# A change to a kernel

A Trainium2 kernel in raw Bass. Each change is traced through the code before it is run; then its result is given, and at the end why.

## The inputs

From the reference program:

~~~python
D_MODEL = 1024
BATCH = 1
SEQ = 512
DEPTH = 1
CHUNK = 64
N_MEM = 256
EPS = 1e-6
A_HEADS = 16
A_KV_HEADS = 2
A_HEAD_DIM = 64
A_GROUP = A_HEADS // A_KV_HEADS
WINDOW = 128
WIN_CHUNKS = WINDOW // CHUNK
KEY_SPAN = WIN_CHUNKS * CHUNK
REL_BUCKETS = 32
REL_MAX_DIST = WINDOW
X_HEADS = 4
X_HEAD_DIM = 128
POOL_WINDOWS = (2, 4, 8, 16)
POOL_GROUPS = len(POOL_WINDOWS)
POOL_GROUP_DIM = 128
POOL_WIDTH = POOL_GROUPS * POOL_GROUP_DIM
N_BRANCH = 3
D_FF = -(-8 * D_MODEL // 768) * 256
A_Q = A_HEADS * A_HEAD_DIM
A_KV = A_KV_HEADS * A_HEAD_DIM
X_Q = X_HEADS * X_HEAD_DIM
IN_COLS = A_Q + 2 * A_KV + X_Q + POOL_WIDTH + N_BRANCH * D_MODEL
kernel_name = "hybrid_swa_sink_pool_memxattn_block"
_drawn_inputs = setup_inputs
def setup_inputs(seed: int = 0) -> dict:
    key = jax.random.key(seed)
    ks = jax.random.split(key, 24)
    f32 = jnp.float32
    def nrm(k, shape, fan_in):
        return jax.random.normal(k, shape, f32) * (fan_in ** -0.5)
    def gain(k, shape):
        return jnp.ones(shape, f32) + 0.02 * jax.random.normal(k, shape, f32)
    L = DEPTH
    return {
        "x": jax.random.normal(ks[0], (BATCH, SEQ, D_MODEL), f32),
        "mem": jax.random.normal(ks[1], (BATCH, N_MEM, D_MODEL), f32),
        "norm_mix_pre": gain(ks[2], (L, D_MODEL)),
        "norm_mix_post": gain(ks[3], (L, D_MODEL)),
        "norm_mem": gain(ks[4], (L, D_MODEL)),
        "w_in": nrm(ks[5], (L, D_MODEL, IN_COLS), D_MODEL),
        "rel_bias": 0.1 * jax.random.normal(ks[6], (REL_BUCKETS, A_HEADS), f32),
        "attn_sinks": 0.5 * jax.random.normal(ks[7], (L, A_HEADS), f32),
        "w_mem_kv": nrm(ks[8], (L, D_MODEL, 2 * X_Q), D_MODEL),
        "w_pool_map": nrm(ks[9], (L, POOL_GROUPS, POOL_GROUP_DIM, POOL_GROUP_DIM), POOL_GROUP_DIM),
        "pool_scale": gain(ks[10], (L, POOL_WIDTH)),
        "w_branch_a": nrm(ks[11], (L, A_Q, D_MODEL), A_Q),
        "w_branch_x": nrm(ks[12], (L, X_Q, D_MODEL), X_Q),
        "w_branch_p": nrm(ks[13], (L, POOL_WIDTH, D_MODEL), POOL_WIDTH),
        "w_out": nrm(ks[14], (L, D_MODEL, D_MODEL), D_MODEL),
        "norm_ffn_pre": gain(ks[15], (L, D_MODEL)),
        "norm_ffn_post": gain(ks[16], (L, D_MODEL)),
        "w_ffn_gate": nrm(ks[17], (L, D_MODEL, D_FF), D_MODEL),
        "w_ffn_up": nrm(ks[18], (L, D_MODEL, D_FF), D_MODEL),
        "w_ffn_down": nrm(ks[19], (L, D_FF, D_MODEL), D_FF),
    }
def setup_inputs(seed=0):
    import zlib
    import numpy as np
    out = dict(_drawn_inputs(seed))
    spreads = {}
    factors = {'norm_mix_pre': 3.073,
     'norm_mix_post': 3.653,
     'norm_mem': 8.0,
     'rel_bias': 14.997,
     'attn_sinks': 64.0,
     'pool_scale': 9.841,
     'norm_ffn_pre': 3.447,
     'norm_ffn_post': 51.976}
    for name, (base, spread) in spreads.items():
        noise = np.random.default_rng([zlib.crc32(name.encode()), seed]).standard_normal(out[name].shape)
        drawn = base * np.exp(spread * noise) if base else spread * noise
        out[name] = __import__('jax').numpy.asarray(drawn.astype(out[name].dtype))
    for name, factor in factors.items():
        out[name] = (out[name] * factor).astype(out[name].dtype)
    return out
~~~

## The kernel

This version passes the check below. Parts that the changes do not touch are left out, as marked.

~~~python
import math
from contextlib import ExitStack
import numpy as np
import concourse.bass as bass
from concourse import mybir
F32 = mybir.dt.float32
F32R = mybir.dt.float32r
BF16 = mybir.dt.bfloat16
ALU = mybir.AluOpType
ACT = mybir.ActivationFunctionType
AX_X = mybir.AxisListType.X
P = 128
SEQ, D, N_MEM = 512, 1024, 256
TT, MT, KT = SEQ // P, N_MEM // P, D // P
CHUNK = 64
NC_ = SEQ // CHUNK
A_HEADS, HD, GROUPS = 16, 64, 2
# ... lines 18 to 32 left out
A_UNITS = GROUPS * NC_ // 2
# ... lines 34 to 41 left out
OPS = 7
# ... lines 43 to 49 left out
MEM_SUM = 9
MEM_TURNS = 12
# ... lines 52 to 59 stand in the diff
    exact = nb // 2
    large = exact + (np.log(np.maximum(n, 1) / exact) / np.log(KEYS / exact) * (nb - exact)).astype(np.int32)
# ... lines 62 to 91 left out
def encoder_block(nc, x, x_t, mem_t, g_mix_pre, g_mix_post, g_mem, w_in, rel_bias, sinks, w_mem_kv, w_pool_map,
# ... lines 93 to 96 left out
    tiles = [t for s in steps for t in s]
    tile_no = {t: n for n, t in enumerate(tiles)}
    step_end = np.cumsum([len(s) for s in steps]).tolist()
    at_stream = {g: n for n, g in enumerate(stream)}
    UNIT0 = steps.index([("q", 5)])
# ... lines 102 to 108 left out
    def ap(t, offset, pattern):
        return bass.AP(t.tensor, t.offset + offset, pattern)
    def row_bcast(v, n=D):
        return ap(v, 0, [[0, P], [1, n]])
    BASE = 16512
    def sb(name, kb, shape, dt=F32):
        return nc.alloc_sbuf_tensor_at(name, shape, dt, offset=BASE + int(kb * KB))
    raw = [sb(f"raw{i}", 8 * i, [P, 2, 1024]) for i in range(2)]
# ... lines 117 to 121 left out
    gates = sb("gates", 72, [P, 12, SEQ])
# ... lines 123 to 149 left out
    late_gates = sb("late_gates", 160, [P, 8, SEQ])
# ... lines 151 to 154 left out
    late_kept = {"U1": sb("late_U1", 204, [P, 2, 2 * P]), "U2": sb("late_U2", 200, [P, 2, 2 * P])}
    late_kept["U3"] = late_kept["U1"]
    late_t = {b: (sb(f"late_{b}", lo, [P, 4, 2 * P]), sb(f"late_{b}_hi", hi, [P, 4, 2 * P], F32R),
                  sb(f"late_{b}_lo", lo, [P, 4, 2 * P], F32R))
# ... lines 159 to 171 stand in the diff
    x1 = sb("x1", 128, [P, TT, D])
    g_post_b = sb("g_post_b", 144, [P, D])
    h2 = {}
    for i, b in enumerate(("B11", "B21", "B12", "B22")):
        h2[b] = [sb(f"{b}_{part}", 148 + 8 * i + 4 * m, [P, 4, 2 * P], F32R) for m, part in enumerate(("hi", "lo"))]
    for i, b in enumerate(("T1", "T2", "T3", "T4")):
        h2[b] = [sb(f"{b}_{part}", 40 + 8 * i + 4 * m, [P, 4, 2 * P], F32R) for m, part in enumerate(("hi", "lo"))]
# ... lines 179 to 181 left out
    plain = {b: sb(f"{b}_f32", 112 + 4 * i, [P, 4, 2 * P]) for i, b in enumerate(("B11", "B21", "B12", "B22"))}
    plain |= {b: sb(f"{b}_f32", 96 + 4 * i, [P, 4, 2 * P]) for i, b in enumerate(("T1", "T2", "T3", "T4"))}
    sums = [sb("sum_odd", 180, [P, 4, 2 * P]), sb("sum_even", 184, [P, 4, 2 * P])]
    op_at = [72, 76, 80, 16, 20, 24, 28]
    op_slot = [[sb(f"op{i}_{part}", a, [P, 4, 2 * P], F32R) for a, part in zip(at, ("hi", "lo"))]
               for i, at in enumerate(((72, 76), (80, 192), (16, 20), (24, 28)))]
    up_out, gate_out = sb("up_out", 32, [P, 2, SEQ]), sb("gate_out", 36, [P, 2, SEQ])
    kept = {u: sb(u, 196 + 2 * n, [P, 2, 2 * P]) for n, u in enumerate(("U1", "U2", "U3"))}
    y_post = [sb(f"y_post{i}", 32 + 4 * i, [P, D]) for i in range(2)]
    w_block = {b: sb(b, a, [P, BLOCK_K, 512]) for b, a in (("W11", 148), ("W21", 156), ("W22", 172), ("W12", 180))}
    s_sum = {b: sb(b, a, [P, BLOCK_K, 2 * P]) for b, a in (("S1", 188), ("S2", 164), ("S4", 168))}
# ... lines 193 to 226 left out
    denom = small("denom", [P, 8])
    inv_denom = small("inv_denom", [P, 8])
# ... lines 229 to 234 stand in the diff
    with ExitStack() as ctx:
        pair = [ctx.enter_context(nc.psum_tensor(f"pair{i}", [P, 2, SEQ], F32)) for i in range(4)]
# ... lines 237 to 258 left out
        def sem(name):
            return ctx.enter_context(nc.semaphore(name))
# ... lines 261 to 263 left out
        mem_first = sem("mem_first")
        row_in = [sem(f"row_in{k}") for k in range(KT)]
# ... lines 266 to 272 stand in the diff
        ones_ready = sem("ones_ready")
        pool_chain, vec_chain = sem("pool_chain"), sem("vec_chain")
        weights_hi, weights_split = sem("weights_hi"), sem("weights_split")
# ... lines 276 to 280 left out
        tile_full, tile_copied, tile_merged = sem("tile_full"), sem("tile_copied"), sem("tile_merged")
# ... lines 282 to 284 left out
        o_full, o_hi_done, o_split = sem("o_full"), sem("o_hi_done"), sem("o_split")
# ... lines 286 to 293 left out
        late_in = {b: sem(f"late_{b}_in") for b in ("A11", "A12", "A21", "A22")}
        late_sums, late_hi, late_split, late_done = (sem(n) for n in ("late_sums", "late_hi", "late_split", "late_done"))
# ... lines 296 to 304 stand in the diff
        s_made, t_made, blocks_hi, blocks_split, rows_done = (sem(n) for n in ("s_made", "t_made", "blocks_hi", "blocks_split", "rows_done"))
        u_copied, v_made, rows_added, filler_done = (sem(n) for n in ("u_copied", "v_made", "rows_added", "filler_done"))
# ... lines 307 to 349 left out
        def wait_split_free(eng, s):
            kind, n = stream[s]
            if kind == "step" and A0 <= n < A0 + 3:
                eng.wait_ge(late_done, OPS * len(LATE) - 2 + n - A0)
            elif kind == "step" and n >= 3:
                eng.wait_ge(tile_full, step_end[n - 3])
            elif kind == "out" and n == 0:
                eng.wait_ge(tile_merged, merged_no[tiles[-1]])
            elif kind == "out" and n == 1:
                eng.wait_ge(mrg_split, 4)
# ... lines 360 to 366 stand in the diff
            elif kind == "ffn" and n < 3:
                eng.wait_ge(br_done, 2 * OPS)
            elif kind == "ffn" and n == 3:
                eng.wait_ge(out_full, TT)
            elif kind == "down":
                i = n - K0
                if i == 0:
                    eng.wait_ge(blocks_out, 4 * PAIRS)
                elif i == 3:
                    eng.wait_ge(down_used, 1)
                else:
                    eng.wait_ge(blocks_split, block_number({1: 4, 2: 5, 4: BATCH + 4, 5: BATCH + 5}[i], 2))
# ... lines 379 to 397 left out
        def split_hi(eng, s):
            if s < KT:
                eng.wait_ge(row_in[s], 16)
            elif s % 2 == 0:
                eng.wait_ge(raw_in[s // 2 % 2], raw_count(s // 2))
            wait_split_free(eng, s)
            hi, src = split_at(s)[0], raw_view(s)
# ... lines 405 to 409 left out
        def split_lo(eng, s):
            hi, lo = split_at(s)
# ... lines 412 to 445 left out
        ROW_MOVES, SCALE_BANK = 38, 6
# ... lines 447 to 471 left out
        LATE_UP = at_stream[("step", A0)] // 2 % 2
# ... lines 473 to 488 left out
        block_ins = list(late_in.values())
        def br_token(name, hi):
            if name[0] == "T":
                return br_t[name][1 if hi else 2][:, :, :]
            k, t = 4 * (int(name[1]) - 1), 2 * P * (int(name[2]) - 1)
            return (oa_hi if hi else oa_lo)[:, k:k + 4, t:t + 2 * P]
        def br_part(v, b):
            j, half = (BRANCH[b // 4] + 2 * (b % 4 in (1, 2)), b % 4 in (1, 3))
# ... lines 497 to 502 stand in the diff
            return f[:, bass.ds(2 * j, 2), :]
        def h2_at(t, h, hi):
            return h2[f"B{h + 1}{t // 2 + 1}"][0 if hi else 1][:, :, P * (t % 2):P * (t % 2) + P]
        block = ctx.enter_context(nc.Block())
        @block.sync
        def _(sp):
            chunks = len(stream) // 2
            def load_half(c, h, signal, cols=slice(0, 1024)):
                src, dst = chunk_halves(stream[2 * c])[h], raw_of(c)[:, h, :]
                if c < KT // 2:
                    src, dst = src[:, cols], dst[:, cols]
                if len(src.shape) == 3:
                    dst = dst.rearrange("p (k n) -> p k n", k=4)
                sp.dma_start(dst, src).then_inc(signal, 16)
            def load_chunk(c):
                sp.wait_ge(weights_split, 2 if c == 4 else 2 * c - 2)
                for h in range(2):
                    load_half(c, h, raw_in[c % 2])
            def load_row(k):
                if k == 6:
                    sp.wait_ge(weights_split, 4)
# ... lines 524 to 528 left out
            sp.dma_start(g_mem_c[:, :], g_mem).then_inc(gain_loaded["mem"], 16)
# ... lines 530 to 568 left out
            last_out = at_stream[("out", KT - 1)] // 2
            late_chunk = at_stream[("step", A0)] // 2
# ... lines 571 to 578 left out
            for g in range(len(LATE)):
                if g == 0:
                    sp.wait_ge(weights_split, 2 * late_chunk - 2)
# ... lines 582 to 585 left out
                if g == 0:
                    sp.wait_ge(weights_split, 2 * late_chunk)
# ... lines 588 to 593 left out
            sp.wait_ge(late_sums, 4 * len(LATE))
            load_chunk(late_chunk)
            sp.wait_ge(late_split, late_number(len(LATE) - 1, 5))
            load_chunk(late_chunk + 1)
            def load_branch(n):
                g, m = divmod(n, OPS)
                name = products()[m][1]
# ... lines 601 to 624 stand in the diff
            sp.dma_start(g_ffn_pre_b[:, :], row_bcast(g_ffn_pre)).then_inc(gain_loaded["ffn_pre"], 16)
            for c in range(FFN0 // 2, FFN0 // 2 + 2):
                load_chunk(c)
# ... lines 628 to 632 left out
            sp.wait_ge(weights_split, FFN0 + 2)
            load_block("A11", 1)
            load_block("A12", 1)
            sp.wait_ge(weights_split, FFN0 + 4)
            load_block("A21", 1)
            load_block("A22", 1)
            with sp.Fori(2, PAIRS + 1) as j:
# ... lines 640 to 642 left out
                sp.wait_ge(sums_ready, 4 * j - 4)
                load_block("A12", j)
# ... lines 645 to 651 stand in the diff
                             w_down[k:k + P * BLOCK_K, col:col + 512].rearrange("(k p) n -> p k n", p=P))\
                  .then_inc(block_loaded[name], 16)
            for n, name in enumerate(("W11", "W21")):
# ... lines 655 to 680 left out
        def _(pool):
            pool.memset(ident[:, :], 0.0).then_inc(pool_chain, 1)
            pool.memset(ones[:, :], 1.0).then_inc(ones_ready, 1)
            pool.memset(inv_d[:, :], 1.0 / D).then_inc(ones_ready, 1)
# ... lines 685 to 694 left out
            def link(ins):
                chain[0] += 1
                ins.then_inc(pool_chain, 1)
                pool.wait_ge(pool_chain, chain[0])
# ... lines 699 to 722 left out
            def br_block(name):
                k, r = D // 2 * (int(name[2]) - 1), int(name[1]) - 1
                return w_branch_a[k:k + D // 2, :].rearrange("k (g r n) -> k g r n", g=2, r=2)[:, :, r, :]
# ... lines 726 to 735 stand in the diff
                if g == 0:
                    pool.wait_ge(neg_max_ready, (steps.index([("pin", 0)]) - UNIT0) // 2 + 2)
                if g >= 1:
                    pool.wait_ge(tile_full, tile_no[("map", g - 1)] + 1)
                cur, d, n = src, 1, 0
                while d < w:
                    nxt = pooled[2 + n % 2]
                    link(pool.tensor_tensor(nxt[:, PAD:], cur[:, PAD:], cur[:, PAD - d:PAD + SEQ - d], ALU.add))
                    cur, d, n = nxt, 2 * d, n + 1
                diff = pooled[2 + n % 2]
# ... lines 746 to 756 stand in the diff
            def token_diff(dst, a, b):
                link(pool.tensor_tensor(late_t[dst][0][:, :, :], late_t[a][0][:, :, :], late_t[b][0][:, :, :], ALU.subtract))
            token_block("T3", "B12")
            token_block("T1", "B11")
            token_diff("T1", "T3", "T1")
            token_block("T2", "B22")
            token_diff("T3", "T2", "T3")
            token_diff("T2", "T2", "T1")
# ... lines 765 to 793 stand in the diff
            pool.wait_ge(rows_turned, E_V - KT + 2 * TT)
            pool.wait_ge(turned_split, E_V + 4)
            for h in range(2):
                pool.tensor_tensor(plain[f"B{h + 1}1"][:, :, P:2 * P], h2_at(1, h, True).bitcast(F32),
                                   h2_at(1, h, False).bitcast(F32), ALU.add).then_inc(plain_ready, 1)
# ... lines 799 to 810 left out
        def _(act):
# ... lines 812 to 817 left out
            act.dma_start(g_pre_c[:, :], g_mix_pre).then_inc(gain_loaded["pre"], 16)
# ... lines 819 to 824 left out
            def x_hi(e):
                act.activation(turned_at(e, True), xT_in[:, e, :], ACT.Copy, scale=g_pre_c[:, e:e + 1]).then_inc(turned_hi, 1)
# ... lines 827 to 845 left out
            def o_hi(u):
                act.wait_ge(o_full, u + 1)
                act.activation(o_at(u, True), o_psum(u), ACT.Copy).then_inc(o_hi_done, 1)
            def take(t):
                kind, i = t
                n = tile_no[t]
                src = bk(bank_of[n])
                act.wait_ge(tile_full, n + 1)
                if kind == "map":
                    act.activation(op_hi[:, i, :], src, ACT.Copy, scale=scale_p[:, i:i + 1]).then_inc(map_hi_done, 1)
# ... lines 856 to 859 left out
            def br_operand_hi(n):
                act.wait_ge(block_ins[n % 4], 16 * (len(LATE) + n // 4) + 16)
                if n == 0:
                    act.wait_ge(late_done, OPS * len(LATE))
                elif n < 3:
# ... lines 865 to 887 stand in the diff
            def late_operand_hi(g, m):
# ... lines 889 to 893 left out
                if g == 0 and m < 3:
                    act.wait_ge(tile_full, step_end[A0 - 3 + m])
                if g == 0 and m == 3:
                    act.wait_ge(late_t_made, 1)
                    act.wait_ge(tile_full, tile_no[("gate", EARLY_GATES - 1)] + 1)
                act.activation(late_op[m % 4][0], late_block(name), ACT.Copy).then_inc(late_hi, 1)
            def token_hi(b):
                act.wait_ge(o_full, UNITS)
                act.wait_ge(late_t_made, 1)
                if b == "T4":
                    act.wait_ge(x_row_ready, 2)
                act.activation(late_t[b][1][:, :, :], late_t[b][0][:, :, :], ACT.Copy).then_inc(late_t_hi, 1)
            def late_keep(g, u):
                act.activation(late_kept[u][:, :, :], both("A"), ACT.Copy).then_inc(late_kept_ready, 1)
            def late_sigmoids(g, name):
                act.wait_ge(late_scaled, 2 * g + (1 if name == "gate" else 2))
                v = late_slots(g, name)
                act.activation(v, v, ACT.Sigmoid).then_inc(late_sigmoid, 1)
            def late_group(g):
                late_operand_hi(g, 3)
                if g:
                    act.wait_ge(late_done, OPS * g)
                late_operand_hi(g, 2)
                act.wait_ge(late_done, OPS * g + 1)
# ... lines 918 to 963 left out
            for s in range(NS):
# ... lines 965 to 988 left out
                if s in X_SPLITS:
                    i = X_SPLITS[s]
                    act.wait_ge(gain_loaded["pre"], 16)
# ... lines 992 to 1007 left out
                if s == A0 - 4:
                    token_hi("T2")
                    token_hi("T1")
                if s == A0 - 3:
                    token_hi("T3")
                    token_hi("T4")
# ... lines 1014 to 1050 stand in the diff
            merged_hi(5)
            merged_hi(6)
            out_hi(6)
            merged_hi(7)
            out_hi(7)
# ... lines 1056 to 1061 left out
            def plain_copy(t, signal=plain_ready):
                act.wait_ge(out_full, TT)
                for h in range(2):
                    act.wait_ge(turned_split, E_V + 2 * t + h + 1)
                    act.activation(plain[f"B{h + 1}{t // 2 + 1}"][:, :, P * (t % 2):P * (t % 2) + P], as4(row_bank(t, h)),
                                   ACT.Copy).then_inc(signal, 1)
# ... lines 1068 to 1243 left out
        def _(dve):
            chain = [0]
            def link(ins):
                chain[0] += 1
                ins.then_inc(vec_chain, 1)
                dve.wait_ge(vec_chain, chain[0])
# ... lines 1250 to 1258 left out
            def scaled_take(t):
                kind, i = t
                n = tile_no[t]
                src, row = bk(bank_of[n]), x_rows[tile_step[t] > ROW_MOVES]
# ... lines 1263 to 1273 left out
                elif kind == "q":
                    dst = q[:, i // 2, :, i % 2, :]
                    src, row = (v[:, :].rearrange("p (c t) -> p c t", c=NC_) for v in (src, row))
# ... lines 1277 to 1285 left out
                if kind != "q":
                    src, row = src[:, :], row[:, :]
# ... lines 1288 to 1344 left out
            def o_lo(u):
                dve.wait_ge(o_hi_done, u + 1)
                dve.tensor_tensor(o_at(u, False), o_psum(u), o_at(u, True).bitcast(F32), ALU.subtract)\
                   .then_inc(o_split, 1)
            def map_lo(g):
                dve.wait_ge(map_hi_done, g + 1)
                dve.scalar_tensor_tensor(out=op_lo[:, g, :], in0=bk(bank_of[tile_no[("map", g)]]), scalar=scale_p[:, g:g + 1],
                                         in1=op_hi[:, g, :].bitcast(F32), op0=ALU.mult, op1=ALU.subtract)\
                   .then_inc(tile_merged, 1)
            def merge(t):
                kind, j = t
                n = tile_no[t]
                dve.wait_ge(tile_full, n + 1)
                if kind == "p" and j >= 4:
                    dve.wait_ge(late_sigmoid, 2)
# ... lines 1360 to 1363 left out
                dve.tensor_tensor(dst, bk(bank_of[n]), gate_slot(kind, j), ALU.mult).then_inc(tile_merged, 1)
                if onto:
                    dve.wait_ge(tile_merged, merged_no[t])
                    link(dve.tensor_tensor(mix_slot(j), mix_slot(j), part[:, :], ALU.add))
            def merged_lo(b):
                dve.wait_ge(mrg_hi_done, b + 1)
                dve.tensor_tensor(br_part(mrg_lo, b), br_part(gates, b), br_part(mrg_hi, b).bitcast(F32), ALU.subtract)\
                   .then_inc(mrg_split, 1)
# ... lines 1372 to 1401 stand in the diff
                hi, lo = late_op[m % 4]
                dve.wait_ge(late_hi, late_number(g, m))
                dve.tensor_tensor(lo, late_block(products()[m][1]), hi.bitcast(F32), ALU.subtract).then_inc(late_split, 1)
            def late_weight_sum(g, n):
                out_, a, op, b = (("S1", "A21", ALU.add, "A22"), ("S2", "S1", ALU.subtract, "A11"),
# ... lines 1407 to 1417 left out
            def token_lo(n, b):
                dve.wait_ge(late_t_hi, n)
                dve.tensor_tensor(late_t[b][2][:, :, :], late_t[b][0][:, :, :], late_t[b][1][:, :, :].bitcast(F32),
                                  ALU.subtract).then_inc(late_t_split, 1)
            def late_block_out(g, name, half, bank, u):
                dve.tensor_tensor(late_slots(g, name)[:, :, 2 * P * half:2 * P * half + 2 * P], both(bank),
                                  late_kept[u][:, :, :], ALU.add).then_inc(late_blocks, 1)
# ... lines 1425 to 1429 left out
            def late_last_block(g):
                dve.wait_ge(late_done, OPS * g + OPS)
# ... lines 1432 to 1469 left out
            def mem_evicted(t):
                kind, i = t
                n = tile_no[t]
                src = bk(bank_of[n])
# ... lines 1474 to 1499 left out
            for k in range(2):
                mem_lo_of(k)
                hi, lo = split_at(k)
# ... lines 1503 to 1509 left out
            for s in range(NS):
# ... lines 1511 to 1568 left out
                if s == MEM_TURNS + 1:
                    for e in range(E_X, E_V):
                        dve.wait_ge(rows_turned, e + 1 - KT)
                        if e < E_MV:
                            m = e - E_X
                            ins = dve.tensor_copy(mk[:, :, P * m:P * m + P], as4(bk(4 + e % 4)))
# ... lines 1575 to 1587 stand in the diff
            out_lo(0)
            br_operand_lo(4)
            br_token_lo("T4")
# ... lines 1591 to 1615 stand in the diff
            out_lo(5)
            merged_lo(5)
            br_block_out(1, "C12")
            merged_lo(6)
# ... lines 1620 to 1623 left out
            def gained(t, h, n, number, y=y):
                dve.wait_ge(squares_summed, norm_part[n] + h + 1)
                dve.tensor_tensor(y[t % 2][:, 512 * h:512 * h + 512], row_bank(t, h),
                                  g_post_b[:, 512 * h:512 * h + 512], ALU.mult).then_inc(rows_gained, 1)
# ... lines 1628 to 1631 left out
            def h2_lo(t):
                for h in range(2):
                    dve.wait_ge(turned_hi, E_X + 2 * t + h + 1)
                    dve.tensor_tensor(h2_at(t, h, False), as4(row_bank(t, h)), h2_at(t, h, True).bitcast(F32),
                                      ALU.subtract).then_inc(turned_split, 1)
# ... lines 1637 to 1639 left out
            dve.wait_ge(gain_loaded["post"], 16)
            dve.wait_ge(gain_loaded["ffn_pre"], 16)
            for t in range(TT):
# ... lines 1643 to 1650 left out
                add_rows(t, NORM_MIX + 2 * t, 0, D).then_inc(x1_ready, 1)
# ... lines 1652 to 1655 left out
            def operand_lo(j, m):
                hi, lo = op_slot[m % 4]
# ... lines 1658 to 1676 left out
            def t_lo(b, number):
                hi, lo = h2[b]
# ... lines 1679 to 1837 left out
            dve.tensor_tensor(p_five[:, :, :], p_five[:, :, :], u_two[:, :, :], ALU.add).then_inc(v_made, 1)
# ... lines 1839 to 1843 left out
            for r in range(2):
                add_row("C22", r, u_odd)
            for r in range(2):
                dve.wait_ge(rows_added, 11 + r)
                add_row("C22", r, c22_kept)
            dve.wait_ge(rows_done, 2 * (BATCH + 6) + 2)
# ... lines 1850 to 1856 stand in the diff
                for h in range(2):
# ... lines 1858 to 1862 left out
        def _(pe):
# ... lines 1864 to 1875 left out
            def tile(t, s, midway=None):
# ... lines 1877 to 1879 left out
                if n == first_in_o_bank:
                    pe.wait_ge(o_split, UNITS)
                elif bank_before[n] is not None:
                    before = tiles[bank_before[n]]
                    if before in copied_no:
                        pe.wait_ge(tile_copied, copied_no[before])
                    else:
                        pe.wait_ge(tile_merged, merged_no[before])
                elif bank_of[n] <= O_BANK:
                    pe.wait_ge(mem_rows_out, bank_of[n] + 1)
                if s >= A0:
                    pe.wait_ge(late_blocks, 4 * len(LATE) - (1 if bank_of[n] >= 2 else 0))
# ... lines 1892 to 1908 left out
                    pe.wait_ge(tile_merged, merged_no[("map", 3)])
# ... lines 1910 to 1959 left out
            def unit_scores(u):
# ... lines 1961 to 1967 left out
                if kind == "a":
                    pe.wait_ge(tile_copied, copied_no[("q", 4 * a + 3)])
                    for n in range(8):
                        c, j, half = n // 4, n // 2 % 2, n % 2
                        pr, lo = 2 * half + j, 64 * half
# ... lines 1973 to 2286 left out
        elif name in ("norm_mem", "norm_mix_pre"):
# ... lines 2288 to 2300 left out
~~~

## The check

Each version is built for the chip and then run in the instruction-level simulator with its race detector on. The run must end, and the outputs must be finite and agree with the reference within bounds. A version can fail by a data race, a semaphore race, a deadlock, NaN or inf, wrong values, a read of memory that it has not written, or a refusal by the build. The simulator fills memory that was never written with NaN and refuses most reads of bytes that still belong to an earlier tile. The race detector takes semaphore waits and drains, with what follows from them, as order. Queue order serves between TensorE's matmuls and transposes, except in the row-tile case below; on another engine it does not order a compute instruction's write after an earlier compute instruction's read, whatever the distance. It also counts as data races, when nothing orders them, two engines on one PSUM bank and 32-partition quadrant, reads included; two matmuls from different row tiles of one tiling mode into one bank and quadrant; and two Pool instructions in which different Q7 cores both read or both write the same 16 partitions, the cores being counted from each operand's start partition. A wait on an engine's compute instruction covers its earlier compute instructions. Most reads of SBUF or PSUM bytes last written under another tensor's name are refused, padding included.

## Change 1, to the kernel above

~~~diff
--- before.py
+++ after.py
@@ -52,8 +52,10 @@
 EARLY_GATES = 12
 LATE = (("p", 4), ("a", 0), ("a", 4))
 BRANCH = (0, 4)
+BY_DMA = 5
+BLOCK_ORDER = ("C11", "C22", "C21", "C12")
 TOKEN_SUMS = ("T1", "T3", "T2", "T4")
-TOKEN_SPLITS = ("T1", "T2", "T3", "T4")
+TOKEN_SPLITS = ("T2", "T1", "T3", "T4")
 def bucket_ranges():
     rel = np.arange(-(KEYS - 1), CHUNK)[::-1]
     nb, n = REL_BUCKETS // 2, np.abs(rel)
@@ -159,13 +161,13 @@
               for b, lo, hi in (("T1", 100, 108), ("T2", 104, 124), ("T3", 96, 112), ("T4", 120, 116))}
     br_op = late_op[2:3] + late_op[0:2]
     br_op.append([sb(f"br_op3_{m}", 176 + 4 * n, [P, 4, 2 * P], F32R)[:, :, :] for n, m in enumerate(("hi", "lo"))])
-    br_raw = [sb(f"br_raw{i}", a, [P, 4, 2 * P]) for i, a in enumerate((192, 196, 184, 188))]
+    br_raw = [sb(f"br_raw{i}", a, [P, 4, 2 * P]) for i, a in enumerate((192, 196))]
     br_t = {b: (sb(f"br_{b}", whole, [P, 4, 2 * P]), sb(f"br_{b}_hi", lo + 8, [P, 4, 2 * P], F32R),
                 sb(f"br_{b}_lo", lo, [P, 4, 2 * P], F32R))
-            for b, whole, lo in (("T2", 108, 40), ("T1", 124, 44), ("T3", 104, 56), ("T4", 100, 60))}
+            for b, whole, lo in (("T2", 40, 40), ("T1", 44, 44), ("T3", 56, 56), ("T4", 60, 60))}
     br_kept = {"U1": sb("br_U1", 204, [P, 2, 2 * P]), "U2": sb("br_U2", 202, [P, 2, 2 * P])}
     br_kept["U3"] = br_kept["U1"]
-    br_out = {"C11": br_kept["U1"], "C22": sb("br_C22", 200, [P, 2, 2 * P]), "C21": br_kept["U3"], "C12": br_kept["U2"]}
+    br_out = [sb(f"br_out{i}", 184 + 2 * i, [P, 2, 2 * P]) for i in range(4)]
     out_at = [(80, 84), (72, 76), (40, 48), (44, 52), (56, 64), (60, 68), (196, 200), (88, 92)]
     wo_hi = [sb(f"wo_hi{k}", a, [P, D], F32R) for k, (a, _) in enumerate(out_at)]
     wo_lo = [sb(f"wo_lo{k}", a, [P, D], F32R) for k, (_, a) in enumerate(out_at)]
@@ -229,6 +231,7 @@
     assert small_at[0] <= 207.8
     rel_dram = nc.dram_tensor("rel_scratch", [A_HEADS, 192], F32, kind="Internal").ap()
     br_sum = {s: nc.dram_tensor(f"br_{s}", [D // 2, 4 * P], F32, kind="Internal").ap() for s in ("S1", "S2", "S3", "S4")}
+    br_tok = {b: nc.dram_tensor(f"br_{b}_sum", [P, 8 * P], F32, kind="Internal").ap() for b in TOKEN_SUMS}
     NORM_X, NORM_MIX, NORM_POST, NORM_MEM = 0, TT, 3 * TT, 4 * TT
     norm_parts = [1] * NORM_MIX + [2, 1] * TT + [2] * TT
     norm_part = [sum(norm_parts[:n]) for n in range(len(norm_parts))]
@@ -266,7 +269,7 @@
         x_loaded = [sem(f"x_loaded{i}") for i in range(TT)]
         xT_loaded = [sem(f"xT_loaded{i}") for i in range(4)]
         x_diag_ready, x_scaled, x_row_ready = (sem(n) for n in ("x_diag_ready", "x_scaled", "x_row_ready"))
-        gain_loaded = {n: sem(f"gain_{n}") for n in ("mem", "pre", "post", "ffn_pre", "ffn_post")}
+        gain_loaded = {n: sem(f"gain_{n}") for n in ("mem", "pre", "post", "ffn_pre")}
         rel_loaded, rel_built, rel_saved, bias_loaded = (sem(n) for n in ("rel_loaded", "rel_built", "rel_saved", "bias_loaded"))
         smalls_loaded = sem("smalls_loaded")
         consts_ready, pads_ready, warmed = sem("consts_ready"), sem("pads_ready"), sem("warmed")
@@ -296,9 +299,12 @@
         late_t_made, late_t_hi, late_t_split = (sem(n) for n in ("late_t_made", "late_t_hi", "late_t_split"))
         late_kept_ready, late_blocks, late_scaled = (sem(n) for n in ("late_kept_ready", "late_blocks", "late_scaled"))
         late_sigmoid = sem("late_sigmoid")
-        br_copied, br_added = sem("br_copied"), sem("br_added")
+        sums_stored = sem("sums_stored")
+        tok_made, tok_moved = sem("tok_made"), sem("tok_moved")
+        br_gated = sem("br_gated")
         br_hi, br_split, br_done = sem("br_hi"), sem("br_split"), sem("br_done")
-        br_kept_ready, br_blocks, br_mixed = sem("br_kept_ready"), sem("br_blocks"), sem("br_mixed")
+        br_kept_ready, br_blocks, mixed_last = sem("br_kept_ready"), sem("br_blocks"), sem("mixed_last")
+        br_mixed = [sem(f"br_mixed{i}") for i in range(2)]
         ops_hi, ops_split, product_done = sem("ops_hi"), sem("ops_split"), sem("product_done")
         kept_ready, blocks_out, silu_done = sem("kept_ready"), sem("blocks_out"), sem("silu_done")
         block_loaded = {b: sem(f"{b}_loaded") for b in ("W11", "W21", "W12", "W22")}
@@ -360,7 +366,7 @@
             elif kind == "out" and n < 6:
                 eng.wait_ge(br_done, OPS + n + 1)
             elif kind == "out" and n == 6:
-                eng.wait_ge(br_mixed, 8)
+                eng.wait_ge(br_blocks, 8)
                 eng.wait_ge(br_split, 2 * OPS)
             elif kind == "out":
                 eng.wait_ge(mrg_split, 8)
@@ -497,6 +503,13 @@
             if v is gates and j >= 4:
                 j += 4
             return v[:, j:j + 2, 2 * P * half:2 * P * half + 2 * P]
+        TOKENS_AT = UNIT0 + 2 * A_UNITS
+        def br_buffer(n):
+            if n % 4 < 2:
+                return br_raw[n % 4][:, :, :]
+            return raw[LATE_UP][:, n % 4 - 2, :].rearrange("p (k n) -> p k n", k=4)
+        def wait_merged(eng, b):
+            eng.wait_ge(br_mixed[b % 2], 16 * (b // 2) + 16)
         def both(name):
             return pair["CDAB".index(name)][:, :, 0:2 * P]
         def f_pair(j):
@@ -601,24 +614,29 @@
                 if n < 2:
                     sp.wait_ge(late_split, OPS * len(LATE))
                 elif n < 4:
-                    sp.wait_ge(tile_full, len(tiles))
+                    sp.wait_ge(weights_split, 2 * late_chunk + 2)
                 else:
                     sp.wait_ge(br_split, n - 3)
                 if name[0] == "S":
-                    sp.wait_ge(br_added, 64)
+                    sp.wait_ge(sums_stored, 192)
                     src = br_sum[name].rearrange("(k p) n -> p k n", p=P)[:, :, 2 * P * g:2 * P * g + 2 * P]
                 else:
                     k, col = 4 * (int(name[2]) - 1), P * BRANCH[g] + 2 * P * (int(name[1]) - 1)
                     src = wa_v[:, k:k + 4, col:col + 2 * P]
-                sp.dma_start(br_raw[n % 4][:, :, :], src).then_inc(block_ins[n % 4], 16)
+                sp.dma_start(br_buffer(n), src).then_inc(block_ins[n % 4], 16)
+            sp.wait_ge(sums_stored, 192)
+            sp.wait_ge(late_done, OPS * len(LATE) - 3)
+            for b in TOKEN_SPLITS:
+                sp.dma_start(br_t[b][0][:, :, :], br_tok[b].rearrange("p (k n) -> p k n", k=4)).then_inc(tok_moved, 16)
             load_branch(0)
             load_branch(1)
-            load_chunk(late_chunk + 2)
             for n in range(2, 2 * OPS):
                 load_branch(n)
-            for c in range(late_chunk + 3, last_out + 1):
+            sp.wait_ge(br_split, 2 * OPS - 2)
+            for c in range(late_chunk + 2, last_out + 1):
                 load_chunk(c)
             sp.wait_ge(br_done, 2 * OPS)
+            sp.wait_ge(mixed_last, 4 * len(BRANCH) - BY_DMA)
             for t in range(TT):
                 sp.dma_start(x1[:, t, :], x[P * t:P * t + P, :]).then_inc(x_loaded[t], 16)
             sp.dma_start(g_post_b[:, :], row_bcast(g_mix_post)).then_inc(gain_loaded["post"], 16)
@@ -645,7 +663,7 @@
                 sp.wait_ge(ops_split, OPS * j - 2 * OPS + 6)
                 load_block("A22", j)
             sp.wait_ge(f_ready, 2)
-            sp.dma_start(g_post_b[:, :], row_bcast(g_ffn_post)).then_inc(gain_loaded["ffn_post"], 16)
+            sp.dma_start(g_post_b[:, :], row_bcast(g_ffn_post)).then_inc(gain_loaded["post"], 16)
             def load_w_block(name, g):
                 k, col = P * BLOCK_K * (2 * g + int(name[1]) - 1), 512 * (int(name[2]) - 1)
                 sp.dma_start(w_block[name][:, :, :],
@@ -726,10 +744,10 @@
             def br_summed(name):
                 return br_sum[name].rearrange("k (g n) -> k g n", g=2)
             for name, a in (("S1", "A21"), ("S3", "A11"), ("S2", "A11"), ("S4", "A12")):
-                pool.dma_start(br_summed(name), br_block(a)).then_inc(br_copied, 16)
-            pool.wait_ge(br_copied, 64)
+                pool.dma_start(br_summed(name), br_block(a)).then_inc(sums_stored, 16)
+            pool.wait_ge(sums_stored, 64)
             for name, b in (("S1", "A22"), ("S3", "A21")):
-                pool.dma_start(br_summed(name), br_block(b), accum_op=ALU.add, max_dma_last_dim=4096).then_inc(br_added, 16)
+                pool.dma_start(br_summed(name), br_block(b), accum_op=ALU.add, max_dma_last_dim=4096).then_inc(sums_stored, 16)
             for g, w in enumerate(POOL_WINDOWS):
                 src = pooled[g % 2]
                 pool.wait_ge(tile_copied, copied_no[("pin", g)])
@@ -746,11 +764,13 @@
                 link(pool.tensor_scalar(diff[:, PAD:], cur[:, PAD:], 1.0 / w, 0.0, ALU.mult, ALU.add))
                 link(pool.tensor_tensor(diff[:, PAD:PAD + w - 1], cur[:, PAD:PAD + w - 1], inv_count[:, 0:w - 1], ALU.mult))
                 pool.tensor_tensor(diff[:, PAD:], diff[:, PAD:], src[:, PAD:], ALU.subtract).then_inc(pool_diff_ready, 1)
-            for name, b, before in (("S2", "S1", 32), ("S4", "S2", 48)):
-                pool.wait_ge(br_added, before)
-                pool.dma_start(br_summed(name), br_summed(b), accum_op=ALU.add, max_dma_last_dim=4096).then_inc(br_added, 16)
-            pool.wait_ge(o_full, A_UNITS)
-            pool.wait_ge(tile_full, tile_no[("map", 3)] + 1)
+            for name, b, before in (("S2", "S1", 96), ("S4", "S2", 112)):
+                pool.wait_ge(sums_stored, before)
+                pool.dma_start(br_summed(name), br_summed(b), accum_op=ALU.add, max_dma_last_dim=4096).then_inc(sums_stored, 16)
+            for n, b in enumerate(TOKEN_SUMS):
+                pool.wait_ge(tok_made, n + 1)
+                pool.dma_start(br_tok[b].rearrange("p (k n) -> p k n", k=4), late_t[b][0][:, :, :]).then_inc(sums_stored, 16)
+            pool.wait_ge(sums_stored, 192)
             def token_block(dst, name):
                 link(pool.tensor_tensor(late_t[dst][0][:, :, :], late_token(name, True).bitcast(F32),
                                         late_token(name, False).bitcast(F32), ALU.add))
@@ -765,29 +785,11 @@
             token_block("T4", "B21")
             pool.tensor_tensor(late_t["T4"][0][:, :, :], late_t["T4"][0][:, :, :], late_t["T2"][0][:, :, :], ALU.subtract)\
                 .then_inc(late_t_made, 1)
-            def br_rebuilt(dst, name):
-                link(pool.tensor_tensor(br_t[dst][0][:, :, :], br_token(name, True).bitcast(F32),
-                                        br_token(name, False).bitcast(F32), ALU.add))
-            def br_token_sum(dst, a, b, op=ALU.subtract):
-                pool.tensor_tensor(br_t[dst][0][:, :, :], br_t[a][0][:, :, :], br_t[b][0][:, :, :], op)\
-                    .then_inc(late_t_made, 1)
-                pool.wait_ge(late_t_made, TOKEN_SUMS.index(dst) + 2)
-            pool.wait_ge(o_split, A_UNITS)
-            pool.wait_ge(late_done, OPS * len(LATE) - 3)
-            br_rebuilt("T3", "B12")
-            br_rebuilt("T1", "B11")
-            br_token_sum("T1", "T3", "T1")
-            br_rebuilt("T2", "B22")
-            br_token_sum("T3", "T2", "T3")
-            br_token_sum("T2", "T1", "T2")
-            br_rebuilt("T4", "B21")
-            br_token_sum("T4", "T4", "T2", ALU.add)
-            for b in range(4 * len(BRANCH)):
-                v = br_out[("C11", "C22", "C21", "C12")[b % 4]][:, :, :]
-                pool.wait_ge(br_blocks, b + 1)
-                pool.wait_ge(late_sigmoid, 2 * (b // 4) + 4)
-                link(pool.tensor_tensor(v, v, br_part(late_gates, b), ALU.mult))
-                pool.tensor_tensor(br_part(gates, b), br_part(gates, b), v, ALU.add).then_inc(br_mixed, 1)
+            for b in range(BY_DMA):
+                pool.wait_ge(br_gated, b + 1)
+                if b >= 2:
+                    wait_merged(pool, b - 2)
+                pool.dma_start(br_part(gates, b), br_out[b % 4][:, :, :], accum_op=ALU.add)                    .then_inc(br_mixed[b % 2], 16)
             for n in range(NORM_MIX, NORM_POST):
                 inverse_rms(n)
             pool.wait_ge(out_full, TT)
@@ -865,23 +867,25 @@
                     act.wait_ge(tile_full, step_end[A0 + n - 1])
                 elif n > 3:
                     act.wait_ge(br_done, n - 3)
-                act.activation(br_op[n % 4][0], br_raw[n % 4][:, :, :], ACT.Copy).then_inc(br_hi, 1)
+                act.activation(br_op[n % 4][0], br_buffer(n), ACT.Copy).then_inc(br_hi, 1)
             def br_token_hi(b):
-                act.wait_ge(late_t_made, TOKEN_SUMS.index(b) + 2)
+                act.wait_ge(tok_moved, 64)
                 act.wait_ge(late_done, OPS * len(LATE))
-                act.activation(br_t[b][1][:, :, :], br_t[b][0][:, :, :], ACT.Copy, scale=-1.0 if b == "T1" else 1.0)\
-                   .then_inc(late_t_hi, 1)
+                act.activation(br_t[b][1][:, :, :], br_t[b][0][:, :, :], ACT.Copy).then_inc(late_t_hi, 1)
             def br_keep(g, u):
                 act.wait_ge(br_done, OPS * g + {"U1": 1, "U2": 3, "U3": 5}[u])
                 if u == "U3" or g:
-                    act.wait_ge(br_mixed, 4 * g + {"U1": -1, "U2": 0, "U3": 1}[u])
+                    act.wait_ge(br_blocks, 4 * g + {"U1": -1, "U2": 0, "U3": 1}[u])
                 elif u == "U1":
                     act.wait_ge(late_blocks, 4 * len(LATE))
                 else:
                     act.wait_ge(late_scaled, 2 * len(LATE))
                 act.activation(br_kept[u][:, :, :], both("A"), ACT.Copy).then_inc(br_kept_ready, 1)
             def merged_hi(b):
-                act.wait_ge(br_mixed, b + 1)
+                if b < BY_DMA:
+                    wait_merged(act, b)
+                else:
+                    act.wait_ge(mixed_last, b - BY_DMA + 1)
                 act.activation(br_part(mrg_hi, b), br_part(gates, b), ACT.Copy).then_inc(mrg_hi_done, 1)
             def out_hi(k):
                 split_hi(act, at_stream[("out", k)])
@@ -1014,37 +1018,37 @@
                 if s in (A0 - 2, A0 - 1):
                     late_operand_hi(0, s - A0 + 2)
             br_operand_hi(0)
+            br_token_hi("T2")
             br_token_hi("T1")
             br_operand_hi(1)
-            br_token_hi("T2")
             br_operand_hi(2)
             br_operand_hi(3)
             br_token_hi("T3")
             out_hi(0)
             br_keep(0, "U1")
+            br_token_hi("T4")
             br_operand_hi(4)
-            br_token_hi("T4")
             br_operand_hi(5)
             br_keep(0, "U2")
             br_operand_hi(6)
+            br_operand_hi(7)
             merged_hi(0)
-            br_operand_hi(7)
             br_keep(0, "U3")
             br_operand_hi(8)
             br_operand_hi(9)
+            br_operand_hi(10)
             merged_hi(1)
-            br_operand_hi(10)
-            merged_hi(2)
             br_keep(1, "U1")
             br_operand_hi(11)
+            merged_hi(2)
+            br_operand_hi(12)
             merged_hi(3)
-            br_operand_hi(12)
-            out_hi(1)
             br_keep(1, "U2")
             br_operand_hi(13)
-            merged_hi(4)
+            out_hi(1)
             out_hi(2)
             out_hi(3)
+            merged_hi(4)
             br_keep(1, "U3")
             out_hi(4)
             out_hi(5)
@@ -1372,30 +1376,54 @@
             def br_operand_lo(n):
                 hi, lo = br_op[n % 4]
                 dve.wait_ge(br_hi, n + 1)
-                dve.tensor_tensor(lo, br_raw[n % 4][:, :, :], hi.bitcast(F32), ALU.subtract).then_inc(br_split, 1)
+                dve.tensor_tensor(lo, br_buffer(n), hi.bitcast(F32), ALU.subtract).then_inc(br_split, 1)
             def br_token_lo(b):
                 dve.wait_ge(late_t_hi, TOKEN_SPLITS.index(b) + 5)
                 whole, hi, lo = (v[:, :, :] for v in br_t[b])
-                if b == "T1":
-                    ins = dve.scalar_tensor_tensor(out=lo, in0=whole, scalar=-1.0, in1=hi.bitcast(F32), op0=ALU.mult,
-                                                   op1=ALU.subtract)
-                else:
-                    ins = dve.tensor_tensor(lo, whole, hi.bitcast(F32), ALU.subtract)
-                ins.then_inc(late_t_split, 1)
+                dve.tensor_tensor(lo, whole, hi.bitcast(F32), ALU.subtract).then_inc(late_t_split, 1)
+            def token_rebuilt(dst, name):
+                link(dve.tensor_tensor(late_t[dst][0][:, :, :], br_token(name, True).bitcast(F32),
+                                       br_token(name, False).bitcast(F32), ALU.add))
+            def token_sum(dst, ins):
+                ins.then_inc(tok_made, 1)
+                dve.wait_ge(tok_made, TOKEN_SUMS.index(dst) + 1)
+            def token_sums(i):
+                t1, t2, t3, t4 = (late_t[b][0][:, :, :] for b in ("T1", "T2", "T3", "T4"))
+                if i == 0:
+                    dve.wait_ge(o_split, A_UNITS)
+                    dve.wait_ge(o_full, A_UNITS)
+                    token_rebuilt("T3", "B12")
+                    token_rebuilt("T1", "B11")
+                elif i == 1:
+                    token_sum("T1", dve.tensor_tensor(t1, t1, t3, ALU.subtract))
+                    token_rebuilt("T2", "B22")
+                elif i == 2:
+                    token_sum("T3", dve.tensor_tensor(t3, t2, t3, ALU.subtract))
+                    token_sum("T2", dve.scalar_tensor_tensor(out=t2, in0=t1, scalar=-1.0, in1=t2, op0=ALU.mult, op1=ALU.subtract))
+                else:
+                    dve.wait_ge(tile_full, tile_no[("map", 3)] + 1)
+                    token_rebuilt("T4", "B21")
+                    token_sum("T4", dve.tensor_tensor(t4, t4, t2, ALU.add))
             def br_block_out(g, c):
                 dve.wait_ge(br_done, OPS * g + {"C11": 2, "C22": 5, "C21": 6, "C12": 7}[c])
                 dve.wait_ge(br_kept_ready, 3 * g + {"C11": 1, "C22": 3, "C21": 3, "C12": 2}[c])
-                out = br_out[c][:, :, :]
+                b = 4 * g + BLOCK_ORDER.index(c)
+                out, u = br_out[b % 4][:, :, :], br_kept[{"C11": "U1", "C12": "U2"}.get(c, "U3")][:, :, :]
+                if g:
+                    wait_merged(dve, b - 4)
                 if c == "C22":
-                    if g:
-                        dve.wait_ge(br_mixed, 4 * g - 2)
-                    ins = dve.scalar_tensor_tensor(out=out, in0=both("C"), scalar=-1.0, in1=br_kept["U3"][:, :, :],
-                                                   op0=ALU.mult, op1=ALU.subtract)
+                    ins = dve.scalar_tensor_tensor(out=out, in0=both("C"), scalar=-1.0, in1=u, op0=ALU.mult, op1=ALU.subtract)
                 elif c == "C21":
-                    ins = dve.tensor_tensor(out, both("D"), out, ALU.subtract)
-                else:
-                    ins = dve.tensor_tensor(out, both("B" if c == "C11" else "C"), out, ALU.add)
+                    ins = dve.tensor_tensor(out, both("D"), u, ALU.subtract)
+                else:
+                    ins = dve.tensor_tensor(out, both("B" if c == "C11" else "C"), u, ALU.add)
                 ins.then_inc(br_blocks, 1)
+                dve.wait_ge(br_blocks, b + 1)
+                dve.wait_ge(late_sigmoid, 2 * g + 4)
+                dve.tensor_tensor(out, out, br_part(late_gates, b), ALU.mult).then_inc(br_gated, 1)
+                if b >= BY_DMA:
+                    dve.wait_ge(br_gated, b + 1)
+                    dve.tensor_tensor(br_part(gates, b), br_part(gates, b), out, ALU.add).then_inc(mixed_last, 1)
             def out_lo(k):
                 split_lo(dve, at_stream[("out", k)])
             def late_operand_lo(g, m):
@@ -1575,13 +1603,15 @@
                         else:
                             ins = dve.tensor_copy(v_c[:, 4 * (e - E_MV):4 * (e - E_MV) + 4, :], as4(bk(4 + e % 4)))
                         ins.then_inc(turned_split, 1)
+                if TOKENS_AT <= s < TOKENS_AT + 4:
+                    token_sums(s - TOKENS_AT)
                 if s == A0:
                     br_operand_lo(0)
-                    br_token_lo("T1")
+                    br_token_lo("T2")
+            br_token_lo("T1")
             br_operand_lo(1)
             for t in steps[NS - 1]:
                 merge(t)
-            br_token_lo("T2")
             br_operand_lo(2)
             br_operand_lo(3)
             br_token_lo("T3")
@@ -1591,25 +1621,25 @@
             br_block_out(0, "C11")
             br_operand_lo(5)
             br_operand_lo(6)
+            br_operand_lo(7)
             merged_lo(0)
-            br_operand_lo(7)
             br_block_out(0, "C22")
             br_operand_lo(8)
             br_block_out(0, "C21")
             br_operand_lo(9)
-            merged_lo(1)
             br_block_out(0, "C12")
             br_operand_lo(10)
+            merged_lo(1)
+            br_operand_lo(11)
             merged_lo(2)
-            br_operand_lo(11)
-            merged_lo(3)
             br_block_out(1, "C11")
             br_operand_lo(12)
+            merged_lo(3)
+            br_operand_lo(13)
             out_lo(1)
-            br_operand_lo(13)
-            merged_lo(4)
             out_lo(2)
             out_lo(3)
+            merged_lo(4)
             br_block_out(1, "C22")
             out_lo(4)
             br_block_out(1, "C21")
@@ -1850,7 +1880,7 @@
             for r in range(2):
                 add_row("C21", r, c21_kept)
             dve.wait_ge(rows_added, 16)
-            dve.wait_ge(gain_loaded["ffn_post"], 16)
+            dve.wait_ge(gain_loaded["post"], 32)
             for t in range(TT):
                 if t >= 2:
                     dve.wait_ge(result_ready, 2 * t - 2)
~~~

### Trace

1. The hunks, in order.
 - Constants `BY_DMA` and `BLOCK_ORDER` are added; `TOKEN_SPLITS` becomes T2, T1, T3, T4.
 - `br_raw` shrinks to 192 and 196. The `br_t` wholes move onto their `lo` bytes (40, 44, 56, 60). `br_out` becomes four 2 KiB tiles at 184 to 192.
 - A DRAM scratch `br_tok` is added; `ffn_post` folds into `post`.
 - Semaphores change: `sums_stored`, `tok_made`, `tok_moved`, `br_gated`, `mixed_last`, and two `br_mixed`.
 - The free wait of out 6 changes. `br_buffer` takes raw halves for n%4 of 2 and 3.
 - SP loads the tokens from DRAM and delays chunk `late_chunk + 2`.
 - Pool stores token sums and issues accumulating DMAs instead of computing.
 - ACT and DVE reorder their splits. DVE builds the tokens and gates the blocks.

2. `sums_stored`. Four copies give 64. The S1 and S3 adds give 96, S2 gives 112 after `wait 96`, and S4 gives 128 after `wait 112`. Four token stores give 192. Every wait equals the total issued before it, so each needs full completion. The Trainium skill's DMA page warns against partial counts with two DMAs in flight; here none can satisfy a wait early. Pool's wait on 192 precedes `token_block`, so the stores have read `late_t` before Pool rewrites it. Closed.

3. Token arithmetic. The old T1 was B12-B11, negated at the split to B11-B12; the new one is `t1 - t3` = B11-B12. T3 is B22-B12 in both. Old T2 was (B12-B11)-B22; new T2 is -T1-B22, the same. T4 adds T2 in both. The splits lose their -1 consistently.

4. DVE hazards in `token_sums`. Each rebuild goes through `link`, which waits on `vec_chain`. Each sum waits `tok_made` of index + 1: T1 1, T3 2, T2 3, T4 4. T3 overwrites t3 after T1's read has been waited for; T2 overwrites t2 after T3's read likewise. Pool stores in the order of `TOKEN_SUMS` with the same counts. The in-place operands are elementwise and equal in layout.

5. Early occupants of 96 to 108. T3, T1 and T2 now wait only for `o_full` and `o_split` at `A_UNITS`, where Pool formerly also waited for map 3 before T3. T4 keeps the map 3 wait. Which tensors occupied these bytes is in left-out lines, as is where `o_lo(7)` stands, so DVE's wait on its own `o_split` cannot be traced further. Nothing printed contradicts either.

6. Does the token load overwrite x operands still in use? SP waits `late_done` 18. From the kept and output counts, products 5 to 7 use T3, T4 and B22. Destinations 40 to 48 and 56 to 64 are half of a 32 KiB range; `lo + 8` (48 to 56, 64 to 72) is written only by `br_token_hi` after `late_done` 21. That split agrees with K blocks 0 to 3 being dead while B22's blocks 4 to 7 are still live, though the addresses of `turned_at` are left out. All Pool token blocks are already finished, because T1 and T2 passed through `late_t_made`.

7. `whole` and `lo` share bytes. The DMA writes under the whole's name; ACT and DVE read that name; DVE then writes `lo`. `tok_moved` is waited at 64, all four loads. ACT splits T2, T1, T3, T4 and DVE waits 5, 6, 7, 8 in that order. Names and counts agree.

8. Raw halves and chunk order. n=2 waits `weights_split` at 2·late_chunk + 2, so both halves of that raw are split. n=2, 6, 10 and 3, 7, 11 follow through `br_split` n-3. The delayed chunk waits `br_split` 12, which covers n=11.

9. Can `out_hi(0)`, which precedes `br_operand_hi(4)`, starve? `br_op[0]` takes `late_op[2]` without waiting for any step, while `br_op[1]` and `br_op[2]` wait for steps A0 and A0+1. That points to two steps from A0 on, filling `late_chunk`, with out 0 and 1 in `late_chunk + 1`, loaded earlier. Out 2 comes after operand 13 on ACT, and its load needs only operand 11 split. No cycle there.

10. `br_mixed`. b=0, 2, 4 raise semaphore 0 to 16, 32, 48; b=1, 3 raise semaphore 1 to 16, 32. Pool waits for b-2 before issuing b, so no two DMAs in flight share one. ACT waits 16·(b//2)+16. DVE rewriting `br_out[b % 4]` for b=4..7 waits for DMA 0..3. Accumulating DMA belongs on the Pool queue, as the Trainium skill's DMA page says, and the destinations are disjoint parts of `gates`. `br_gated` also covers DVE's earlier merges.

11. Blocks 5 to 7. DVE waits `br_blocks`, multiplies, waits `br_gated`, adds, and raises `mixed_last` to 1, 2, 3. `merged_hi(5..7)` wait exactly those; SP waits 3 before loading x1.

12. Kept tiles. U3 reuses U1's bytes after `br_blocks` 1. Group 1 waits 3, 4, 5, meaning C21 has read U3, C12 has read U2, and C11 has read U1. C21 now writes its own tile. Out 6 covers 196 to 204, including U2 at 202, and waits `br_blocks` 8 plus `br_split` 14. `br_out` at 184 is first written after `br_done` 2, which on PE follows every step tile.

13. Queue cycles. DVE's C11 of group 1 needs `br_done` 9 (operand 8) and ACT's fourth keep, which follows `merged_hi(1)`; that needs C22's gating, already issued. `out_hi(1)` needs `mrg_split` 4, issued before `br_operand_lo(13)`. `out_hi(2..5)` need `br_done` 10..13, matching the last uses of T2, T1, T3, T4 in the new order. `merged_hi(4)` needs C11 gated, earlier on DVE. Each request is met by earlier issues.

14. `post`. The first load gives 16 and is waited for early; the second, after `f_ready` 2, gives 32, waited for before the final rows. The two never overlap.

15. Forecast. No printed line yields a fault. The riskiest access is the accumulating DMA into `gates`, closed by `br_gated` before it and `wait_merged` after it. The residual doubt is the placement of token building in unseen steps and the former owners of 96 to 108. A pass is expected.

Verdict before the run: it passes the check (chance of passing: 75 in 100).

### Result

The version passed the check.

## Why change 1 passed

A near version failed with a data race:

~~~text
RaceCondition: Single-core race (core 0)
WRITE(g_ffn_pre_b_180) without proper synchronization with prior op WRITE(br_out2_142) which is DVE instruction #356, but this WRITE is only synchronized with DVE instructions through #351. The current op is SDMA packets on HWDGE queue of SP (qSPDynamicHW) engines 0,1,2,3,4,5,6,7,8,9,10,11,12,13,14,15 (#124 on engine 0).
Prior Instruction I-2587 : DVE TensorTensor wait:S[late_sigmoid]>=6 out=[dt.float32@br_out2_142_set:[[512, 128], [1, 512]]] in=[dt.float32@br_out2_142_set:[[512, 128], [1, 512]], dt.float32@late_gates_99_set+3072:[[4096, 128], [512, 2], [1, 256]]] op=AluOpType.mult  update:S[br_gated]++1
[cut]
~~~

From that version to this one:

~~~diff
--- before.py
+++ after.py
@@ -637,4 +637,5 @@
                 load_chunk(c)
             sp.wait_ge(br_done, 2 * OPS)
+            sp.wait_ge(mixed_last, 4 * len(BRANCH) - BY_DMA)
             for t in range(TT):
                 sp.dma_start(x1[:, t, :], x[P * t:P * t + P, :]).then_inc(x_loaded[t], 16)
~~~

The riskiest place is the reuse of the `br_out` bytes after the last product. `br_done` at 14 tells SP that the products have ended; DVE may still have to form, gate and add the last blocks. The message shows that the bytes of `br_out2` are written next by the load of `g_ffn_pre_b`, which follows `x1` and `g_post_b` on SP.

Here `sp.wait_ge(mixed_last, 4 * len(BRANCH) - BY_DMA)` is a wait for 3. The adds of blocks 5, 6 and 7 raise `mixed_last` to 1, 2, 3, and by the check's rule a wait on an engine's compute instruction covers its earlier compute instructions, so every gating multiply has ended.

The near version lacks that line. Its message names the in-place multiply on `br_out2` as DVE #356, with SP synchronized only through #351. The operand `late_gates` + 3072 and `late_sigmoid` at 6 identify block 6, C21 of the second group, in `br_out[6 % 4]`.

The kernel before the change held C21 in `br_kept["U3"]` at 204; the tiles at 184 and 188 were `br_raw` buffers, read only for operand splits. Moving the outputs there made the wait necessary. The rule comes from the check and the message; the declaration of `g_ffn_pre_b` is left out.

On a chip. No chip run of this version is shown, and a pass in the simulator leaves that open.

The trace in hindsight. The forecast was right. Step 11 recorded the deciding wait, "SP waits 3 before loading x1", with the right count, but tied it to x1 and never asked which load reuses the `br_out` bytes; the message names `g_ffn_pre_b`.

Step 8 is false in "n=2, 6, 10 and 3, 7, 11 follow through `br_split` n-3": n=2 and n=3 wait `weights_split` at 2·late_chunk + 2, and 6, 7, 10, 11 wait `br_split` 3, 4, 7, 8.

Steps 5, 6, 9 and 12 rested partly on left-out lines. The pass settles, for this check, the doubts about the early token sums and the former owners of 96 to 108.

To carry over. When output tiles move onto bytes that a later load overwrites, check that the load waits for the last engine that writes or reads them, here DVE's gating and add, and not only for the matmuls that feed it.
